# Move the label transpose and column-number setup behind the first row maximum, and split the column-number copy around the first reciprocal

A Trainium2 kernel in Tile, reviewed for correctness before it was run.

## The reference

~~~python
import numpy as np
def setup_inputs():
    batch, seq_len, vocab = 8, 1024, 8192
    logits = np.random.randn(batch, seq_len, vocab).astype(np.float32)
    labels = np.random.randint(0, vocab, (batch, seq_len)).astype(np.int32)
    return {
        "logits": logits,
        "labels": labels,
    }
def reference(logits: np.ndarray, labels: np.ndarray) -> np.ndarray:
    logits_max = np.max(logits, axis=-1, keepdims=True)
    exp_logits = np.exp(logits - logits_max)
    softmax = exp_logits / np.sum(exp_logits, axis=-1, keepdims=True)
    batch, seq_len, vocab = logits.shape
    one_hot = np.zeros_like(logits)
    batch_idx = np.arange(batch)[:, None]
    seq_idx = np.arange(seq_len)[None, :]
    one_hot[batch_idx, seq_idx, labels] = 1.0
    return (softmax - one_hot).astype(np.float32)
import numpy as _np_drawn
_drawn = setup_inputs
def setup_inputs():
    _np_drawn.random.seed(115843249)
    return _drawn()
~~~

## The kernel before

This version passed the check below.

~~~python
from contextlib import ExitStack
import concourse.bass as bass
import concourse.tile as tile
from concourse import mybir
from concourse._compat import with_exitstack
P = 128
G = 2
SLOTS = 3
R = SLOTS * G
@with_exitstack
def tile_cross_entropy_backward_kernel(
    ctx: ExitStack,
    tc: tile.TileContext,
    logits: bass.AP,
    labels: bass.AP,
    out: bass.AP,
):
    nc = tc.nc
    fp32 = mybir.dt.float32
    i32 = mybir.dt.int32
    i16 = mybir.dt.int16
    Act = mybir.ActivationFunctionType
    Alu = mybir.AluOpType
    x_nv = logits.flatten_outer_dims()
    o_nv = out.flatten_outer_dims()
    N, V = x_nv.shape
    T = N // P
    B = T // G
    lab_bp = labels.rearrange("a b -> (a b)").rearrange("(b q) -> b q", q=G * P)
    x_b = x_nv.rearrange("(b j p) v -> b p j v", p=P, j=G)
    o_b = o_nv.rearrange("(b j p) v -> b p j v", p=P, j=G)
    const = ctx.enter_context(tc.tile_pool(name="const", bufs=1))
    psum = ctx.enter_context(tc.tile_pool(name="psum", bufs=1, space=bass.MemoryType.PSUM))
    X = const.tile([P, SLOTS, G, V], fp32)
    lab_raw = const.tile([B, G * P], labels.dtype)
    lab_f = const.tile([B, G, P], fp32)
    ident = const.tile([B, B], fp32)
    lab = const.tile([P, G, B], fp32)
    m, s, r = (const.tile([P, T], fp32, name=n) for n in ("m", "s", "r"))
    iota = psum.tile([P, V], i16)
    lab_ps = iota[:].bitcast(fp32)[:, :T].rearrange("p (j b) -> p j b", j=G)
    sem = tc.alloc_semaphore
    first_got = sem("got00")
    lab_got = sem("lab_got")
    labels_in = nc.scalar.dma_start(out=lab_raw[:], in_=lab_bp)
    labels_in.then_inc(lab_got, 16)
    for _ in range(3):
        nc.sync.wait_ge(lab_got, 0)
    first = nc.sync.dma_start(out=X[:, 0, 0, :], in_=x_b[0, :, 0, :])
    first.then_inc(first_got, 16)
    tc.keep_in_program_order(first)
    begun = nc.scalar.nop()
    tc.keep_in_program_order(begun)
    for early in (labels_in, first):
        tc.no_tile_sem_insts.add(early.ins.name)
        tc.add_to_no_dep_group("early", early.ins)
    tc.declare_no_dep(begun.ins, group="early", reason="ordered by their own semaphores")
    tc.declare_fence(begun.ins, group="early")
    with tc.tile_critical(sync_engine=mybir.EngineType.DVE) as section:
        got = [[sem(f"got{i}{q}") if i + q else first_got for q in range(2)] for i in range(SLOTS)]
        put = [[sem(f"put{i}{q}") for q in range(2)] for i in range(SLOTS)]
        dve, pe, pool = (sem(n) for n in ("dve", "pe", "pool"))
        count = {}
        def run(engine, waits, counter, method, **operands):
            for w in waits[:-1]:
                engine.wait_ge(*w)
            instruction = getattr(engine, method)(**operands)
            for w in waits[-1:]:
                instruction._wait_ge(*w)
            step = 16 if method == "dma_start" else 1
            instruction.then_inc(counter, step)
            count[counter.name] = count.get(counter.name, 0) + step
            return counter, count[counter.name]
        w_raw = (lab_got, 16)
        w = run(nc.gpsimd, [], pool, "memset", ap=ident[:], constant=0.0)
        w_ident = run(
            nc.gpsimd, [w], pool, "affine_select",
            out=ident[:], in_=ident[:], compare_op=Alu.not_equal, fill=1.0,
            base=0, pattern=[[-1, B]], channel_multiplier=1,
        )
        made = X[:, SLOTS - 1, G - 1, :].bitcast(i16)[:, :V]
        w_made = run(
            nc.gpsimd, [], pool, "iota", out=made, pattern=[[1, V]], base=0, channel_multiplier=0
        )
        step = mybir.dt.size(labels.dtype) // 4
        lab32 = lab_raw[:].bitcast(i32).rearrange("b (j p s) -> b j p s", j=G, s=step)
        w_lab = run(nc.vector, [w_raw], dve, "tensor_copy", out=lab_f[:], in_=lab32[:, :, :, 0])
        for j in range(G):
            w = run(
                nc.tensor, [w_ident, w_lab], pe, "transpose",
                out=lab_ps[:, j, :], in_=lab_f[:, j, :], identity=ident[:],
            )
        w_turned = run(nc.vector, [w], dve, "tensor_copy", out=lab[:], in_=lab_ps)
        w_iota = run(
            nc.vector, [w_turned, w_made], dve, "tensor_scalar",
            out=iota[:].bitcast(i32), in0=made.bitcast(i32), scalar1=0, scalar2=None, op0=Alu.bitwise_or,
        )
        def per_parity(name):
            return [sem(f"{name}{j}") for j in range(G)]
        max_of, exp_of, inv_of, scl_of, sub_of = map(per_parity, ("max", "exp", "inv", "scl", "sub"))
        def slot(k):
            return X[:, k // G, k % G, :]
        def column(a, k):
            return a[:, k : k + 1]
        def load(t):
            b, j = divmod(t, G)
            k = t % R
            after = [(put[k // G][q], t // R * 16) for q in range(G)] if t >= R else []
            after = after[j : j + 1] or [w_iota] * (t == R - 1)
            run(nc.sync, after, got[k // G][j], "dma_start", out=slot(k), in_=x_b[b, :, j, :])
        def row_max(k, n):
            run(
                nc.vector, [(got[k // G][k % G], n)], max_of[k % G], "tensor_reduce",
                out=column(m, k), in_=slot(k), axis=mybir.AxisListType.X, op=Alu.max, negate=True,
            )
        def row_exp(k, n):
            run(
                nc.scalar, [(max_of[k % G], n)], exp_of[k % G], "activation", out=slot(k),
                in_=slot(k), func=Act.Exp, bias=column(m, k), scale=1.0, accum_out=column(s, k),
            )
        def invert(k, n):
            run(
                nc.vector, [(exp_of[k % G], n)], inv_of[k % G], "reciprocal",
                out=column(r, k), in_=column(s, k),
            )
        def row_scale(k, n, c=slice(0, V)):
            run(
                nc.scalar, [(inv_of[k % G], n)], scl_of[k % G], "activation", out=slot(k)[:, c],
                in_=slot(k)[:, c], func=Act.Copy, bias=0.0, scale=column(r, k),
            )
        def subtract(k, n, label, c=slice(0, V)):
            run(
                nc.vector, [(scl_of[k % G], n)], sub_of[k % G], "scalar_tensor_tensor",
                out=slot(k)[:, c], in0=iota[:, c], scalar=label, in1=slot(k)[:, c],
                op0=Alu.is_equal, op1=Alu.subtract, reverse1=True,
            )
        def store(k, n, target, c=slice(0, V)):
            run(
                nc.scalar, [(sub_of[k % G], n)], put[k // G][k % G], "dma_start",
                out=target[:, c], in_=slot(k)[:, c],
            )
        def counter(engine, first):
            reg = engine.alloc_register(f"from{first}")
            engine.reg_mov(reg, first)
            return reg
        ROUNDS = T // R
        count[first_got.name] = 16
        for t in range(1, T):
            load(t)
        row_max(0, 16)
        row_exp(0, 1)
        for t in range(R):
            k, n = t % R, t // G + 1
            invert(k, n)
            row_max((k + 1) % R, 16 * ((t + 1) // R + 1))
            subtract(k, n, lab[:, t % G, t // G : t // G + 1])
        done = [counter(nc.vector, SLOTS + q + 1) for q in range(SLOTS)]
        landed = counter(nc.vector, 32)
        with nc.vector.Fori(SLOTS, ROUNDS * SLOTS, SLOTS) as b:
            for k in range(R):
                invert(k, done[k // G])
                if k == R - 1:
                    nc.vector.reg_add(landed, landed, 16)
                row_max((k + 1) % R, landed)
                subtract(k, done[k // G], lab[:, k % G, bass.ds(b + k // G, 1)])
            for reg in done:
                nc.vector.reg_add(reg, reg, SLOTS)
        done = [counter(nc.scalar, q + 1) for q in range(SLOTS)]
        with nc.scalar.Fori(0, ROUNDS * SLOTS, SLOTS) as b:
            for k in range(R):
                row_scale(k, done[k // G])
                if k == R - 1:
                    for reg in done[: SLOTS - 1]:
                        nc.scalar.reg_add(reg, reg, SLOTS)
                row_exp((k + 1) % R, done[(k + 1) % R // G])
                target = o_b[bass.ds(b + k // G, 1), :, k % G, :]
                store(k, done[k // G], target.rearrange("o p v -> (o p) v"))
            nc.scalar.reg_add(done[-1], done[-1], SLOTS)
        for t in range(ROUNDS * R, T - 1):
            k, n = t % R, t // G + 1
            invert(k, n)
            row_max(k + 1, 16 * (ROUNDS + 1))
            row_scale(k, n)
            row_exp(k + 1, n + k % G)
            subtract(k, n, lab[:, t % G, t // G : t // G + 1])
            store(k, n, o_b[t // G, :, t % G, :])
        k, n = (T - 1) % R, B
        invert(k, n)
        for q in range(4):
            c = slice(q * V // 4, (q + 1) * V // 4)
            row_scale(k, n, c)
            subtract(k, n + q, lab[:, G - 1, B - 1 : B], c)
        half = V // 2
        store(k, n + 1, o_b[B - 1, :, G - 1, :], slice(0, half))
        stored = {}
        for t in range(T):
            stored[t % R] = stored.get(t % R, 0) + 16
        for q in sorted(range(R), key=lambda q: (k - q) % R):
            nc.tensor.wait_ge(put[q // G][q % G], stored[q])
        nc.scalar.wait_ge(sub_of[k % G], n + 3)
    last = nc.scalar.dma_start(out=o_b[B - 1, :, G - 1, half:], in_=slot(k)[:, half:])
    tc.declare_no_dep(last.ins, f"I-{int(last.ins.name[2:]) + 9}", reason="ordered by the section's own semaphores")
_INS = ['logits', 'labels']
_OUTS = [((8, 1024, 8192), 'float32')]
def kernel(**inputs):
    import numpy as _np
    import concourse.bacc as _bacc
    import concourse.tile as _tile
    from concourse import mybir as _mybir
    from concourse.bass_utils import run_bass_kernel_spmd as _run
    nc = _bacc.Bacc("TRN2", target_bir_lowering=False, num_devices=1)
    arrays, args = {}, []
    for name in _INS:
        a = _np.ascontiguousarray(inputs[name])
        if a.dtype.kind in "iu":
            a = a.astype(_np.int64)
        arrays[f"in_{name}_dram"] = a
        args.append(nc.dram_tensor(f"in_{name}_dram", a.shape, _mybir.dt.from_np(a.dtype), kind="ExternalInput").ap())
    for i, (shape, dtype) in enumerate(_OUTS):
        dt = _mybir.dt.from_np(_np.dtype(dtype))
        args.append(nc.dram_tensor(f"out_{i}_dram", shape, dt, kind="ExternalOutput").ap())
    with _tile.TileContext(nc) as tc:
        tile_cross_entropy_backward_kernel(tc, *args)
    r = _run(nc, [arrays], core_ids=[0])
    got = tuple(r.results[0][f"out_{i}_dram"] for i in range(len(_OUTS)))
    return got[0]
~~~

## The change

The setup work on VectorE (label conversion, label copy out of PSUM, copy of the column numbers into PSUM) used to run before the first row maximum. The new order runs the first `row_max(0, 16)` as soon as its load lands, and does the label copy and most of the column-number copy while ScalarE computes the first exponential. The last `LATE = 256` columns are written after `invert(0, 1)`, so the first reciprocal and the scaling that depends on it start earlier. The load that reuses the scratch slot now waits for the second, final piece of the copy.

~~~diff
--- before.py
+++ after.py
@@ -6,8 +6,9 @@
 P = 128
 G = 2
 SLOTS = 3
 R = SLOTS * G
+LATE = 256
 @with_exitstack
 def tile_cross_entropy_backward_kernel(
     ctx: ExitStack,
     tc: tile.TileContext,
@@ -81,28 +82,20 @@
         made = X[:, SLOTS - 1, G - 1, :].bitcast(i16)[:, :V]
         w_made = run(
             nc.gpsimd, [], pool, "iota", out=made, pattern=[[1, V]], base=0, channel_multiplier=0
         )
-        step = mybir.dt.size(labels.dtype) // 4
-        lab32 = lab_raw[:].bitcast(i32).rearrange("b (j p s) -> b j p s", j=G, s=step)
-        w_lab = run(nc.vector, [w_raw], dve, "tensor_copy", out=lab_f[:], in_=lab32[:, :, :, 0])
-        for j in range(G):
-            w = run(
-                nc.tensor, [w_ident, w_lab], pe, "transpose",
-                out=lab_ps[:, j, :], in_=lab_f[:, j, :], identity=ident[:],
-            )
-        w_turned = run(nc.vector, [w], dve, "tensor_copy", out=lab[:], in_=lab_ps)
-        w_iota = run(
-            nc.vector, [w_turned, w_made], dve, "tensor_scalar",
-            out=iota[:].bitcast(i32), in0=made.bitcast(i32), scalar1=0, scalar2=None, op0=Alu.bitwise_or,
-        )
         def per_parity(name):
             return [sem(f"{name}{j}") for j in range(G)]
         max_of, exp_of, inv_of, scl_of, sub_of = map(per_parity, ("max", "exp", "inv", "scl", "sub"))
         def slot(k):
             return X[:, k // G, k % G, :]
         def column(a, k):
             return a[:, k : k + 1]
+        def number_columns(waits, c):
+            return run(
+                nc.vector, waits, dve, "tensor_scalar", out=iota[:, c].bitcast(i32),
+                in0=made[:, c].bitcast(i32), scalar1=0, scalar2=None, op0=Alu.bitwise_or,
+            )
         def load(t):
             b, j = divmod(t, G)
             k = t % R
             after = [(put[k // G][q], t // R * 16) for q in range(G)] if t >= R else []
@@ -144,15 +137,30 @@
             engine.reg_mov(reg, first)
             return reg
         ROUNDS = T // R
         count[first_got.name] = 16
+        step = mybir.dt.size(labels.dtype) // 4
+        lab32 = lab_raw[:].bitcast(i32).rearrange("b (j p s) -> b j p s", j=G, s=step)
+        w_lab = run(
+            nc.vector, [w_raw, (first_got, 16)], dve, "tensor_copy", out=lab_f[:], in_=lab32[:, :, :, 0]
+        )
+        row_max(0, 16)
+        row_exp(0, 1)
+        for j in range(G):
+            w = run(
+                nc.tensor, [w_ident, w_lab], pe, "transpose",
+                out=lab_ps[:, j, :], in_=lab_f[:, j, :], identity=ident[:],
+            )
+        run(nc.vector, [w], dve, "tensor_copy", out=lab[:], in_=lab_ps)
+        number_columns([w_made], slice(0, V - LATE))
+        invert(0, 1)
+        w_iota = number_columns([], slice(V - LATE, V))
         for t in range(1, T):
             load(t)
-        row_max(0, 16)
-        row_exp(0, 1)
         for t in range(R):
             k, n = t % R, t // G + 1
-            invert(k, n)
+            if t:
+                invert(k, n)
             row_max((k + 1) % R, 16 * ((t + 1) // R + 1))
             subtract(k, n, lab[:, t % G, t // G : t // G + 1])
         done = [counter(nc.vector, SLOTS + q + 1) for q in range(SLOTS)]
         landed = counter(nc.vector, 32)
~~~

## The check

The check is the build for the chip, then a run in the instruction-level simulator with its race detector on. The run must end, and the outputs must be finite and agree with the reference within bounds. The ways it can end:

A. it passes
B. a data race: two accesses to the same memory (SBUF, PSUM or DRAM) that nothing orders
C. a semaphore race: a wait that different increments can meet, or an increment or clear that is not ordered with a wait and can change what the wait sees
D. deadlock or hang: instructions wait on each other for ever, whether the build finds the cycle, the simulator stops, or the run times out
E. NaN or inf turns up in an output or on the way
F. wrong values: finite, but they differ from the reference by more than the check allows
G. a read of memory that was never written or still holds another tile's data, or an access out of bounds
H. the build refuses the kernel: no space, an operand or instruction that the hardware rules do not allow, or a check of the builder such as low-precision accumulation
I. the chip stops the program with an error

## The review, before the run

The section is a `tile_critical`, so every ordering must come from the semaphores passed to `run`. The new VectorE order is: `lab_f` copy, `row_max(0)`, `lab` copy, `number_columns` on columns 0..7935, `invert(0)`, `number_columns` on 7936..8191, `row_max(1)`, `subtract(0)`.

**Late columns of `iota` (least trust).** `w_iota = number_columns([], slice(V - LATE, V))` writes 256 int16 columns (512 bytes, bank 7). `subtract(0, 1, ...)` reads `iota[:, 0:8192]`, and its only wait is `scl_of[0] >= 1`. That count comes from `row_scale(0)`, which waited for `inv_of[0] >= 1`, which `invert(0)` raised. `invert(0)` is issued before the late write, so the chain covers nothing after it.

`row_max(1)` lies between, but it waits only for the load's `got[0][1]`. The late write raises `dve` to 4, and only `load(5)` on the sync queue waits for that. No semaphore path runs from the late write to the read in `subtract(0)`; only VectorE issue order separates them.

The Trainium skill, "VectorE: DVE Perf Modes", says the drain between VectorE instructions does not make a same-engine read after write safe. It also reports that one intervening op removed the stale read in its measurement. `row_max(1)` would therefore probably hide it on silicon, but a detector working from semaphores has no edge to use.

Later subtracts are safe. `subtract(1)` depends on `invert(1)`, which is issued after the late write and completes after it.

**`lab_ps` under `iota`.** `lab_ps` is the first 64 fp32 of `iota`, that is int16 columns 0..127. The old copy waited for `[w_turned, w_made]`; the new first piece waits for `[w_made]` only. The `lab` copy's read and the overwrite that follows it are now ordered only by VectorE program order. This is a write after a read on an in-order engine, so it is milder, but it is a second removed edge.

The old version had a semaphore path for every same-engine dependency traced, including memset to `affine_select` and `w_turned` to the copy. That suggests such edges are needed.

**Early columns and `lab`.** Both are written before `invert(0)`. Its increment implies they finished, and `inv_of`, then `scl_of`, carries that to `subtract(0)`. Safe.

**`made` in slot 5.** The GpSimd iota raises `pool` to 3, and the first piece waits for it. The second piece follows on the same engine, so the wait covers it. `load(5)` waits for `(dve, 4)`, after both reads. Safe.

**Counts.** `dve` gives 1 for `lab_f`, 2 for `lab`, and 3 and 4 for the two pieces. The transposes wait for 1 and `load(5)` for 4, all raised in order by one engine. `first_got` reaches 16 once; its next increment is `load(6)`, which needs `put[0][0] >= 16`. No semaphore race.

**Deadlock.** The `lab_f` copy waits only for two DMAs. The transposes need `pool >= 2` and `dve >= 1`. `invert(0)` needs `exp_of[0]`, which needs `row_max(0)`, now earlier. `load(1)` to `load(4)` have no wait, and `load(5)` follows `invert(0)`, which needs only load 0. No cycle.

**Shapes and build.** The int32 views are 3968 and 128 wide, and offset 7936 is even, so both bitcasts align. PSUM writes stay 4-byte. `run` accepts an empty wait list. The `+ 9` name offset is relative to `last`, and nothing after `last` changed. Tile sizes are unchanged.

**Numerics and initialisation.** The two pieces cover all 8192 columns exactly once. `if t: invert(k, n)` avoids a double reciprocal for t = 0, so `inv_of` counts are unchanged. If VectorE executes in order, the values are right. The open question is whether program order alone satisfies the detector.

Chances: A 33%, B 60%, C 1%, D 1%, E 0.5%, F 1.5%, G 1%, H 1.5%, I 0.5%.

Forecast: B

## The result

The version failed with a data race.

~~~text
RaceCondition: Single-core race (core 0)
WRITE(iota_69) without proper synchronization with prior op READ(iota_69) which is DVE instruction #3, but this WRITE is only synchronized with DVE instructions through #1.
Prior Instruction I-91 : DVE TensorCopy wait:S[pe]>=2 out=[dt.float32@lab_65_set:[[64, 128], [1, 64]]] in=[dt.float32@iota_69_set:[[4096, 128], [1, 64]]]  update:S[dve]++1
Current Instruction I-92 : DVE TensorScalarPtr wait:S[pool]>=3 out=[dt.int32@iota_69_set:[[4096, 128], [1, 3968]]] in=[dt.int32@X_61_set+40960:[[49152, 128], [1, 3968]], 0] op0=AluOpType.bitwise_or reverse0=False op1=AluOpType.bypass reverse1=False apply_transpose=False is_tensor_scalar_addr=False is_scalar_tensor_tensor=False is_tensor_tensor_scan=False negate_second_output=False  update:S[dve]++1
Prior Instruction Traceback:
Current Instruction Traceback:
~~~

## The repair

A later version passed the same check. Against the failing version:

~~~diff
--- before.py
+++ after.py
@@ -121,9 +121,9 @@
                 nc.scalar, [(inv_of[k % G], n)], scl_of[k % G], "activation", out=slot(k)[:, c],
                 in_=slot(k)[:, c], func=Act.Copy, bias=0.0, scale=column(r, k),
             )
-        def subtract(k, n, label, c=slice(0, V)):
-            run(
-                nc.vector, [(scl_of[k % G], n)], sub_of[k % G], "scalar_tensor_tensor",
+        def subtract(k, n, label, c=slice(0, V), also=()):
+            run(
+                nc.vector, [*also, (scl_of[k % G], n)], sub_of[k % G], "scalar_tensor_tensor",
                 out=slot(k)[:, c], in0=iota[:, c], scalar=label, in1=slot(k)[:, c],
                 op0=Alu.is_equal, op1=Alu.subtract, reverse1=True,
             )
@@ -150,8 +150,8 @@
                 nc.tensor, [w_ident, w_lab], pe, "transpose",
                 out=lab_ps[:, j, :], in_=lab_f[:, j, :], identity=ident[:],
             )
-        run(nc.vector, [w], dve, "tensor_copy", out=lab[:], in_=lab_ps)
-        number_columns([w_made], slice(0, V - LATE))
+        w_turned = run(nc.vector, [w], dve, "tensor_copy", out=lab[:], in_=lab_ps)
+        number_columns([w_turned, w_made], slice(0, V - LATE))
         invert(0, 1)
         w_iota = number_columns([], slice(V - LATE, V))
         for t in range(1, T):
@@ -161,7 +161,7 @@
             if t:
                 invert(k, n)
             row_max((k + 1) % R, 16 * ((t + 1) // R + 1))
-            subtract(k, n, lab[:, t % G, t // G : t // G + 1])
+            subtract(k, n, lab[:, t % G, t // G : t // G + 1], also=[w_iota] * (t == 0))
         done = [counter(nc.vector, SLOTS + q + 1) for q in range(SLOTS)]
         landed = counter(nc.vector, 32)
         with nc.vector.Fori(SLOTS, ROUNDS * SLOTS, SLOTS) as b:
~~~

## Which parts matter

Each of these was run through the same check:

- only the part of the repair at lines 124 to 126 (from `def subtract(k, n, label, c=slice(0, V)):`) of the failing version: failed with a data race, as before
- only the part of the repair at lines 153 to 154 (from `run(nc.vector, [w], dve, "tensor_copy", out=lab[:], in_=lab_ps)`) of the failing version: failed with a data race ("RaceCondition: Single-core race (core 0) / READ(iota_69) without proper synchronization with prior op WRITE(iota_69) which is DVE instruction #6, but this READ is only synchronized with DVE instructions through #5. / Prior Instruction I-95 : DVE TensorScalarPtr out=[dt.int32@iota_69_set+3968:[[4096, 128], [1, 128]]] in=[dt.int32@X_61_set+44928:[[49152, 128], [1, 128]], 0] op0=AluOpType.bitwise_or reverse0=False op1=AluOpType.bypass reverse1=False apply_transpose=False is_tensor_scalar_addr=False is_scalar_tensor_tensor=False is_tensor_tensor_scan=False n")
- the repair without its part at lines 153 to 154 (from `run(nc.vector, [w], dve, "tensor_copy", out=lab[:], in_=lab_ps)`) of the failing version: failed with a data race, as before
- the repair without its part at lines 164 to 164 (from `subtract(k, n, lab[:, t % G, t // G : t // G + 1])`) of the failing version: failed with a data race ("RaceCondition: Single-core race (core 0) / READ(iota_69) without proper synchronization with prior op WRITE(iota_69) which is DVE instruction #6, but this READ is only synchronized with DVE instructions through #5. / Prior Instruction I-95 : DVE TensorScalarPtr out=[dt.int32@iota_69_set+3968:[[4096, 128], [1, 128]]] in=[dt.int32@X_61_set+44928:[[49152, 128], [1, 128]], 0] op0=AluOpType.bitwise_or reverse0=False op1=AluOpType.bypass reverse1=False apply_transpose=False is_tensor_scalar_addr=False is_scalar_tensor_tensor=False is_tensor_tensor_scan=False n")

## Why

Two dependencies through `iota` lost their semaphore path, and the tool reported the one that comes first in issue order.

**The reported race.** `lab_ps` is a view of the first T = 8192 / 128 = 64 fp32 values of `iota`, which is 256 bytes per partition. `run(nc.vector, [w], dve, "tensor_copy", out=lab[:], in_=lab_ps)` reads them. Next, `number_columns([w_made], slice(0, V - LATE))` writes 7936 int16 columns from offset 0, printed as 3968 int32, and so overwrites those 256 bytes.

Counted in issue order, VectorE's instructions are:

1. the `lab_f` copy
2. `row_max(0, 16)`
3. the `lab` copy
4. the early column write
5. `invert(0, 1)`
6. the late column write
7. `row_max(1)`
8. `subtract(0)`

So the tool's "DVE instruction #3" is the `lab` copy, and the current instruction is #4. The "through #1" follows from the waits. The `lab` copy waited for `pe` >= 2, and the transposes had waited for `w_lab`, which is #1. The early write itself waits only for `pool` >= 3, from GpSimd. Nothing VectorE has waited for reports #3 complete.

The kernel before had this edge as `[w_turned, w_made]`. The change dropped the result of the `lab` copy and the wait on it.

**The second race.** `w_iota = number_columns([], slice(V - LATE, V))` is #6, and `subtract(0)` reads all of `iota`. Its wait on `scl_of[0]` leads back through `row_scale(0)` and `inv_of[0]` to `invert(0, 1)`, which is #5. This matches the later message, "DVE instruction #6, but this READ is only synchronized with DVE instructions through #5". In the kernel before, the whole column copy preceded `row_max(0, 16)`, so the same chain covered it.

**The repair.** Lines 153 to 154 keep `w_turned` and wait for it. `dve` is 1 after the `lab_f` copy and 2 after the `lab` copy, so the wait for 2 means the read is complete. Line 164 makes `subtract(0)` wait for `w_iota`, which is `dve` >= 4. Lines 124 to 126 only give `subtract` a way to take that wait. Later subtracts need nothing extra, since `invert(1)` is issued after the late write.

The runs separate the two:

- Without lines 153 to 154, the run fails as before.
- With only those lines, or with everything except line 164, the second race appears.
- With only lines 124 to 126, the run fails as before, since the default `also=()` adds no wait.

Lines 153 to 154 and line 164 are therefore each necessary to this repair. The full repair without lines 124 to 126 was not run; the call at line 164 would then pass an argument that `subtract` does not take.

Both waits are on the completion of the instruction that must finish first, so they cure the missing order and do not merely hide it from the checker. Moving the first row maximum and the new `lab_f` wait on `first_got` stay in the passing version, so they are not at fault.

The evidence does not settle whether the unordered program would have given wrong numbers, because no output comparison is shown. Putting the late write before `invert(0, 1)` should also remove the second race by the same chain, at the cost of the earlier reciprocal (not run).

## On a chip

The runs shown do not settle harm on a chip. The Trainium skill's page "VectorE: DVE Perf Modes" measured stale same-engine reads straight after a write and found that one intervening op removed them; `row_max(1)` lies between the late write and `subtract(0)`, so that race would probably be hidden there. The reported race is a write after a read, which that page did not measure.

## The review in hindsight

The forecast was right. The deciding step was following `subtract(0)`'s wait back through `scl_of` and `inv_of` and finding that "the chain covers nothing after it", since `invert(0)` is issued before the late write. The later partial runs confirmed that edge exactly.

The real flaw is the ranking. The tool first reported the other edge, which the review described as "a write after a read on an in-order engine, so it is milder, but it is a second removed edge". Calling it milder gave no reason why the detector would treat the two kinds of dependency differently.

The code argued against that. The kernel before waited on `w_turned` for this same overwrite, although both instructions were on VectorE. The early write also comes first in issue order, so it was the better guess for the first report. The 33% left for A rested on the same doubt about whether program order counts.

## What to carry to other kernels

When waits are written by hand and code is moved, list every overlap of memory between instructions of the same engine (VectorE, ScalarE or GpSimd), writes after reads included, and find a semaphore path or an explicit drain for each; the race detector did not accept issue order here. Views that share storage, such as a temporary carved from a larger PSUM tile, need this too. When a write is split and part of it moves past the instruction whose increment used to cover it, follow the reader's wait back to the exact instruction it reports. Since each run shown reported one race, check the remaining edges after curing the first.
